# A change to a kernel

A Trainium2 kernel in Tile. Each change is traced through the code before it is run; then its result is given, and at the end why.

## The inputs

From the reference program:

~~~python
D_MODEL = 1024
BATCH = 1
SEQ = 256
DEPTH = 2
HEAD_DIM = 64
A_Q_HEADS = 8
A_KV_HEADS = 2
A_GROUP = A_Q_HEADS // A_KV_HEADS
WINDOW = 128
BLOCK = 128
ROPE_THETA = 500000.0
ROPE_DIM = HEAD_DIM // 4
A_WIDTH = A_Q_HEADS * HEAD_DIM
KV_WIDTH = A_KV_HEADS * HEAD_DIM
B_GROUPS = 8
B_GROUP_DIM = 64
B_WIDTH = B_GROUPS * B_GROUP_DIM
CHUNK = 128
EVEN_IN_WIDTH = A_WIDTH + 2 * KV_WIDTH + 2 * B_WIDTH
EVEN_MIX_WIDTH = A_WIDTH + B_WIDTH
POOL_WINDOWS = (2, 4, 8, 16)
POOL_GROUPS = len(POOL_WINDOWS)
POOL_WIDTH = D_MODEL
POOL_GROUP_DIM = POOL_WIDTH // POOL_GROUPS
MEM_LEN = 256
X_HEADS = 4
X_HEAD_DIM = D_MODEL // X_HEADS
N_EXPERTS = 16
N_EXPERT_GROUPS = 4
EXPERTS_PER_GROUP = N_EXPERTS // N_EXPERT_GROUPS
TOP_K = 2
D_EXPERT = D_MODEL // 2
ALPHA = (2.0 * DEPTH) ** 0.25
BETA = (8.0 * DEPTH) ** -0.25
LN_EPS = 1e-5
GRID_W = 64
CTX_LEN = 256
N_MIXERS = 3
Q_BLOCK = 128
ROPE_BASE = 10000.0
NORM_EPS = 1e-6
DIFF_DH = 64
DIFF_HEADS = D_MODEL // (2 * DIFF_DH)
def setup_inputs(seed=0):
    out = dict(first_inputs(seed))
    for name, value in second_inputs(seed + 1).items():
        if name != "x":
            out[name + "_2"] = value
    return out
def setup_inputs(seed=0):
    import zlib
    import numpy as np
    out = dict(_drawn_inputs(seed))
    spreads = {}
    factors = {'l0_sinks': 8.0,
     'l0_sgu_ln_b': 5.392,
     'ada_b_2': 3.25,
     'norm1_g_2': 8.0,
     'norm2_g_2': 6.848,
     'diff_q_norm_2': 8.0,
     'diff_k_norm_2': 8.0,
     'diff_lambda_q1_2': 64.0,
     'diff_lambda_k1_2': 64.0,
     'diff_lambda_q2_2': 8.0,
     'diff_lambda_k2_2': 8.0,
     'diff_subln_2': 8.0,
     'gqa_q_norm_2': 8.0,
     'gqa_k_norm_2': 8.0}
    for name, (base, spread) in spreads.items():
        noise = np.random.default_rng([zlib.crc32(name.encode()), seed]).standard_normal(out[name].shape)
        drawn = base * np.exp(spread * noise) if base else spread * noise
        out[name] = jnp.asarray(drawn.astype(out[name].dtype))
    for name, factor in factors.items():
        out[name] = (out[name] * factor).astype(out[name].dtype)
    return out
~~~

## The kernel

This version passes the check below. Parts that the changes do not touch are left out, as marked.

~~~python
import math
from contextlib import ExitStack
import numpy as np
import concourse.bass as bass
import concourse.tile as tile
from concourse import mybir
F32 = mybir.dt.float32
F32R = mybir.dt.float32r
I32 = mybir.dt.int32
AF = mybir.ActivationFunctionType
OP = mybir.AluOpType
AX = mybir.AxisListType.X
# ... lines 13 to 17 left out
SLOTS = 64
# ... lines 19 to 26 left out
def _axial(n_tokens, head_dim):
# ... lines 28 to 30 left out
    half = head_dim // 2
# ... lines 32 to 80 left out
        for nh in range(2):
# ... lines 82 to 109 left out
        for s, nm in enumerate("gb"):
# ... lines 111 to 132 left out
        for nm in ("gate", "up"):
# ... lines 134 to 176 left out
def _build(nc, tc, A, out, ctx, order, plan):
    V, S, T, G = nc.vector, nc.scalar, nc.tensor, nc.gpsimd
# ... lines 179 to 181 left out
    def big(shape, dt, nm):
        return bp.tile(shape, dt, tag="big", name=nm, bufs=8)
    def q4(shape, dt, nm):
        return bp.tile(shape, dt, tag="q4", name=nm, bufs=7)
    def s2(shape, dt, nm):
        return bp.tile(shape, dt, tag="s2", name=nm, bufs=8)
    def xt_(nm):
        return bp.tile([128, 1024], F32, tag="x", name=nm, bufs=4)
    def sm(n, nm, dt=F32):
        return sp.tile([128, n], dt, tag="sm" if n <= 8 else "sm2", name=nm, bufs=24 if n <= 8 else 12)
    def mm(shape, nm="mm", tag="A"):
        return pp.tile(shape, F32, tag=tag, name=nm, bufs=3)
    def tp(shape, nm="tp", tag="tp"):
        return pp.tile(shape, F32, tag=tag, name=nm, bufs=2 if tag == "tp" else 3)
# ... lines 196 to 198 left out
    ident = cst[:, C_ID:C_ID + 128]
# ... lines 200 to 202 left out
    def split(hi, lo, src, E=V, H=None):
        (H.tensor_copy if H else S.copy)(hi, src)
        E.tensor_sub(lo, src, hi.bitcast(F32))
# ... lines 206 to 213 left out
    class Stream:
        used, split, loaded, limit, lo, age, whole = 0, 0, 0, 2, (V, V), 0, 2
# ... lines 216 to 275 left out
    W.ready, W.raws, W.held = [], [], []
    def mm3(ps, sh, sl, mh, ml, start, stop_):
        T.matmul(ps, sh, mh, start=start, stop=False)
        T.matmul(ps, sh, ml, start=False, stop=False)
        T.matmul(ps, sl, mh, start=False, stop=stop_)
    def rsqrt(v, n, nm, V=V):
# ... lines 282 to 297 left out
    def tm_half(pss, ts_, xh, xl, halves, k0, nk, width=512):
# ... lines 299 to 306 left out
        pss = [mm([128, 512], f"{name}{t}", tag) for t in range(T_)]
# ... lines 308 to 315 left out
        ps = mm([128, 2, 256], nm)
# ... lines 317 to 362 left out
    def add_ln(idx, x_old, wname, xh, xl, nm, before, between, after, mid=None):
        gb = ln_gb(idx, nm)
        tt = big([128, 2, 1024], F32, nm + "tt")
        st = [sm(16, nm + "st") for _ in range(2)]
        pss, hs = ln_first(tt, st, x_old, wname, xh, xl, mid)
# ... lines 368 to 380 left out
    def ln_acc(tt, st, x_old, t, nh, ps, mid=None):
# ... lines 382 to 386 left out
    def ln_first(tt, st, x_old, wname, xh, xl, mid=None):
        pss = tm_w(wname, (0, 1), xh, xl, mid=mid)
        for t in range(2):
            ln_acc(tt, st, x_old, t, 0, pss[t])
        pss = [mm([128, 512], f"{wname}n{t}", "B") for t in range(2)]
# ... lines 392 to 394 left out
    def add_ln_router(l, x_old, wname, xh, xl, nm):
        gb = ln_gb(3 * l + 1, nm)
        tt = big([128, 2, 1024], F32, nm + "tt")
        st = [sm(16, nm + "st") for _ in range(2)]
        pss, hs = ln_first(tt, st, x_old, wname, xh, xl)
        zh, zl = big([128, 2, 1024], F32R, "zh"), big([128, 2, 1024], F32R, "zl")
# ... lines 401 to 403 left out
        def turn(t, kq):
            p = ps_T[t, kq] = tp([128, 4, 128])
            for i in range(4):
                k = 4 * kq + i
                T.transpose(p[:, i], tt[:, t, k * 128:(k + 1) * 128], ident)
        def turned(t, kq):
            split(th[:, 4 * kq:4 * kq + 4, t * 128:t * 128 + 128], tl[:, 4 * kq:4 * kq + 4, t * 128:t * 128 + 128],
                  ps_T.pop((t, kq)))
        def logits(t):
            for i, s in enumerate((th, tl)):
# ... lines 414 to 416 left out
        def unit(t):
# ... lines 418 to 420 left out
            S.copy(zh[:, t], tt[:, t])
        def rest():
            unit(1)
            for t in range(2):
                G.tensor_sub(zl[:, t], tt[:, t], zh[:, t].bitcast(F32))
            for t in range(2):
                for i, op in enumerate((OP.mult, OP.add)):
                    G.tensor_tensor(tt[:, t], tt[:, t], gb[:, i], op=op)
        ps_T = {}
        S.activation(gb, gb, AF.Copy, scale=ALPHA)
# ... lines 431 to 435 left out
        stats.append(ln_moments(nm, st[0]))
# ... lines 437 to 444 left out
        pl = mm([128, 2, 32], "logit", "B")
# ... lines 446 to 448 left out
        stats.append(ln_moments(nm, st[1]))
# ... lines 450 to 454 left out
        for t, (m, r) in enumerate(stats):
# ... lines 456 to 458 left out
        return tt, zh, zl, lg, rest
# ... lines 460 to 464 left out
    def ada_half(l, j, r, tag):
        w = W.get(f"ada{l}", 2 * j + r, True)
        if r == 0:
            ada_rows.append(mm([128, 512], "ada", tag))
        ps = ada_rows[0]
# ... lines 470 to 475 left out
        row = s2([128, 512], F32, "adar")
        S.copy(row, ps)
        def finish():
            p = mm([128, 4, 128], "adat", tag)
            for b in range(4):
                T.transpose(p[:, b], row[:, b * 128:b * 128 + 128], ident)
# ... lines 482 to 490 left out
        ada_ends.append(finish)
    def ada_gain(l, half):
        a = ada[l][:, 3 * half + 1]
        g = prm[:, (P_N1, P_N2)[half] + 8 * l:(P_N1, P_N2)[half] + 8 * l + 8]
        for c in range(2):
            V.scalar_tensor_tensor(a[:, c], a[:, c], 1.0, g, op0=OP.add, op1=OP.mult)
    def ada_gate(l, half, tag):
        p = mm([128, 128], "gT", tag)
        T.transpose(p[:16], ada[l][:, 3 * half + 2].rearrange("p x k -> p (x k)"), ident)
        gr = s2([128, 128], F32, "gr")
        V.tensor_copy(gr[:16], p[:16])
        G.dma_start(gscr[l][half], gr[:16])
    def gate_row(l, i, c):
        g = q4([128, 1024], F32, "gate") if i == 0 else big([128, 2, 1024], F32, "gate")[:, 0]
# ... lines 505 to 509 left out
    def ada_go(n=1, tag="A"):
# ... lines 511 to 521 left out
    def load_mem(E=V, H=None):
        h, l = big([128, 8, 256], F32R, "memTh"), big([128, 8, 256], F32R, "memTl")
        raw = W.get("memT", 0, True)
        for q in range(4):
            src = raw[q // 2][:, 512 * (q % 2):512 * (q % 2) + 512].rearrange("p (k c) -> p k c", k=2)
            split(h[:, 2 * q:2 * q + 2], l[:, 2 * q:2 * q + 2], src, E, H)
# ... lines 528 to 533 left out
    else:
        W.used = W.split = W.loaded = 1
# ... lines 536 to 539 left out
        for q in range(4):
            c = slice(512 * q, 512 * q + 512)
            nc.sync.dma_start(rx[:, c], A["xT"][:, c])
            nc.sync.dma_start(rwk[:, c], A["w_in0"][0][:, c])
        for q in range(4):
            d, c = (slice(None), slice(2 * q, 2 * q + 2)), slice(512 * (q % 2), 512 * (q % 2) + 512)
            split(xh[d], xl[d], rxv[d])
            hi, lo = wkv[q // 2]
            split(hi[:, c], lo[:, c], rwk[:, 512 * q:512 * q + 512])
    pkv = [mm([128, 256], f"pkv{t}", "B") for t in range(2)]
    tm_half(pkv, (0, 1), fmt(xh), fmt(xl), wkv, 0, 8, 256)
    W.load(2)
    nc.sync.dma_start(posi, A["pos"])
    nc.sync.dma_start(cst, A["cst"])
# ... lines 554 to 567 left out
    V.tensor_tensor(rc, rc, ang, op=OP.max)
# ... lines 569 to 571 left out
    V0 = s2([128, 2, 256], F32, "V0")
    qks = []
    for t in range(2):
        V0v = V0[:, t].rearrange("p (h d e) -> p h d e", h=2, d=2)
        vsrc = pkv[t][:, 128:].rearrange("p (h e) -> p h e", h=2)
        for d in range(2):
            S.copy(V0v[:, :, d], vsrc)
        qk = q4([128, 12, 64], F32, "qk")
        V.tensor_copy(qk[:, 8:10], pkv[t][:, :128].rearrange("p (h e) -> p h e", h=2))
        qks.append(qk)
    pq = tm_w("w_in0", (1, 2), fmt(xh), fmt(xl))
    msk = q4([128, 1024], F32, "msk")[:, :M_N]
    nc.sync.dma_start(msk, A["msk"])
    nc.sync.dma_start(prm, A["prm"])
    nc.sync.dma_start(rows, A["rows"][:, :R_LAM].to_broadcast([128, R_LAM]))
    kds = []
    for t in range(2):
        qk = qks[t]
        S.copy(qk[:, :8].rearrange("p h e -> p (h e)"), pq[t])
        cb = rc[:, 8 * t:8 * t + 8][:, None, :].to_broadcast([128, 10, 8])
        sb = rs[:, 8 * t:8 * t + 8][:, None, :].to_broadcast([128, 10, 8])
        ra, rb = s2([128, 10, 2, 8], F32, "ra"), s2([128, 10, 2, 8], F32, "rb")
# ... lines 594 to 598 left out
        kd = s2([128, 2, 2, 64], F32, "kd")
        for d in range(2):
            V.tensor_copy(kd[:, :, d], qk[:, 8:10])
        kds.append(kd)
    ug = q4([128, 2, 8, 64], F32, "ug")
    pbu = tm_w("w_in0", (3, 4), fmt(xh), fmt(xl))
    wg = q4([128, 8, 128], F32, "wg")
    nc.sync.dma_start(wg, A["sguwT"].rearrange("p (g t) -> p g t", g=8))
    rw = s2([128, 128], F32, "rwraw")
    nc.sync.dma_start(rw, A["router"])
    qkT = big([128, 6, 256], F32, "qkT")
    for t in range(2):
        for half in range(2):
            n = 4 if half == 0 else 2
            p = tp([128, 4, 128])
            for i in range(n):
                src = qks[t][:, 2 * i:2 * i + 2].rearrange("p h e -> p (h e)") if half == 0 else \
                    kds[t][:, i].rearrange("p d e -> p (d e)")
                T.transpose(p[:, i], src, ident)
            S.copy(qkT[:, 4 * half:4 * half + n, t * 128:(t + 1) * 128], p[:, :n])
# ... lines 619 to 622 left out
    for t in range(2):
        W_ = (1 + t) * 128
        Sc = big([128, 8, 256], F32, "Sc")
        for hp in range(4):
            ps = mm([128, 2, 256], "sc", "B")
            h0 = 4 * (hp // 2) + hp % 2
            b = slice((hp % 2) * 64, (hp % 2) * 64 + 64)
# ... lines 630 to 638 left out
        V.tensor_tensor(m, m, sink, op=OP.max)
# ... lines 640 to 644 left out
        Scs.append(Sc)
        dens.append((den, es))
# ... lines 647 to 652 left out
    vt = q4([128, 2, 8, 64], F32, "vt")
    trio = cp.tile([128, 2, 128], F32R, name="trio")
    S.copy(trio, msk[:, M_TRI:M_TRI + 256].rearrange("p (a b) -> p a b", a=2))
    rwhl, rwgb, raff = [], [], []
    for l in range(2):
        hl, gb = cp.tile([128, 8, 32], F32R, name=f"rwhl{l}"), s2([128, 8, 32], F32, "rwgb")
# ... lines 659 to 662 left out
        split(hl[:, :, :16], hl[:, :, 16:], gb[:, :, :16], G, G)
        rwhl.append(hl)
        rwgb.append(gb)
    def router_affine():
        for l in range(2):
            ps = mm([128, 32], "raff", "B")
# ... lines 669 to 673 left out
            raff.append(r)
# ... lines 675 to 683 left out
    def mem_k(l, j, kT):
        ps = fm_chunk(f"xk{l}", j, memh, meml, "memk")
        S.copy(kT[:, 2 * j:2 * j + 2], ps)
    def mem_v(l, nh, vm):
        pss = [mm([128, 512], f"memv{t}") for t in range(2)]
        for i in range(2):
# ... lines 690 to 692 left out
            if i == 1:
                for t in range(2):
                    S.copy(vm[:, t, nh * 512:nh * 512 + 512], pss[t])
# ... lines 696 to 703 left out
    vg = q4([128, 8, 2, 64], F32, "vg")
    units = [(0, 0, 0), (0, 1, 0), (1, 0, 0), (1, 0, 1), (1, 1, 0), (1, 1, 1)]
    PTs, po0 = {}, {}
    def turn0(u):
        t, kh, kc = units[u]
        p = tp([128, 4, 128])
        for i in range(4):
            T.transpose(p[:, i], Scs[t][:, kh * 4 + i, kc * 128:(kc + 1) * 128], ident)
        PTs[u] = s2([128, 4, 128], F32, "PT0")
        S.copy(PTs[u], p)
    def values0(u):
        t, kh, kc = units[u]
        if kc == 0:
            po0[t, kh] = mm([128, 4, 128], "a0", "B")
        po = po0[t, kh]
        T.matmul(po, V0[:, kc, kh * 128:(kh + 1) * 128], PTs[u], start=kc == 0, stop=kc == t)
        if kc == t:
            for o in range(2):
                b = slice(o * 64, o * 64 + 64)
                d = (b, slice(2 * kh, 2 * kh + 2), slice(t * 128, t * 128 + 128))
                split(mh[d], ml[d], po[b, o::2])
    def gate_norm():
# ... lines 726 to 729 left out
        V.tensor_reduce(mu, vf, axis=AX, op=OP.add)
        V.tensor_scalar_mul(mu, mu, 1.0 / 64)
        V.tensor_tensor(vf, vf, bc(mu), op=OP.subtract)
        sq = q4([128, 16, 64], F32, "sq")
        S.activation(sq, vf, AF.Square)
        yield
        V.tensor_reduce(var, sq, axis=AX, op=OP.add)
        V.tensor_scalar(var, var, 1.0 / 64, LN_EPS, op0=OP.mult, op1=OP.add)
        r = rsqrt(var, 16, "sgr")
        V.tensor_tensor(vf, vf, bc(r), op=OP.mult)
        yield
        V.tensor_tensor(vt, vt, gb(0), op=OP.mult)
# ... lines 742 to 749 left out
    sg_gb = q4([128, 2, 512], F32, "sggb")
    nc.sync.dma_start(sg_gb, A["sguln"].to_broadcast([128, 1024]).rearrange("p (a b) -> p a b", a=2))
# ... lines 752 to 758 left out
    for t in range(2):
        nc.sync.dma_start(x[t], A["x"][t])
# ... lines 761 to 769 left out
    pmx = [mm([128, 4, 2, 64], "pmx", "B") for _ in range(2)]
# ... lines 771 to 773 left out
    for t in range(2):
        for q in range(2):
            u = ug[:, t, 4 * q:4 * q + 4]
            tmp = s2([128, 4, 64], F32, "gtmp")
# ... lines 778 to 780 left out
    def gate_T():
        for t in range(2):
            p = tp([128, 4, 128])
            uf = ug[:, t].rearrange("p g c -> p (g c)")
            for i in range(4):
                T.transpose(p[:, i], uf[:, i * 128:(i + 1) * 128], ident)
            d = (slice(None), slice(4, 8), slice(t * 128, t * 128 + 128))
            split(mh[d], ml[d], p)
    V.memset(csil, 0.0)
    S.activation(csil[:, :, :2], prm[:, P_C:P_C + 16].rearrange("p (k c) -> p k c", c=2), AF.Silu)
    def cross(l, x, xh, xl, kT, vm, mid):
        qT = big([128, 8, 256], F32, "xqT")
        for j in range(4):
            ps = fm_chunk(f"xq{l}", j, xh, xl, "xq")
            S.copy(qT[:, 2 * j:2 * j + 2], ps)
# ... lines 796 to 799 left out
        for t in range(2):
            ts_ = slice(t * 128, t * 128 + 128)
            mx, sums = sm(4, "xmx"), sm(4, "xsum")
            for hp in range(2):
                ps = mm([128, 2, 256], "xs", "B")
# ... lines 805 to 810 left out
                P = Ps[t, hp] = s2([128, 2, 256], F32, "xP")
# ... lines 812 to 820 left out
        for t in range(2):
            ts_ = slice(t * 128, t * 128 + 128)
            for hp in range(2):
                p = tp([128, 2, 2, 128])
                for mc in range(2):
                    for i in range(2):
                        T.transpose(p[:, mc, i], Ps[t, hp][:, i, mc * 128:mc * 128 + 128], ident)
                for mc in range(2):
                    (S.copy if mc else V.tensor_copy)(PT[:, mc, 2 * hp:2 * hp + 2, ts_], p[:, mc])
        W.ahead()
        oh, ol = big([128, 8, 256], F32R, "xoh"), big([128, 8, 256], F32R, "xol")
        for h in range(4):
            ps = mm([128, 2, 256], "xo", "B")
# ... lines 834 to 837 left out
            split(oh[:, 2 * h:2 * h + 2], ol[:, 2 * h:2 * h + 2], ps)
        return add_ln_router(l, x, f"xo{l}", fmt(oh), fmt(ol), f"ln2_{l}")
    def exp_exact(e, d, n):
        kf, r, p, sc = (sm(n, "ex" + c) for c in "krps")
        V.tensor_scalar(kf, d, 1.44269504088896341, 12582912.0, op0=OP.mult, op1=OP.add)
# ... lines 843 to 848 left out
        V.tensor_scalar(sc.bitcast(I32), kf, 127.0, 8388608.0, op0=OP.add, op1=OP.mult)
        V.scalar_tensor_tensor(e, p, 1.0, sc, op0=OP.add, op1=OP.mult)
    def gather(l, k, ps, zh, zl, P, dst):
        ks = slice(k * 128, k * 128 + 128)
        for i, z in enumerate((zh, zl)):
            for t in range(2):
                T.matmul(ps, z[:, t, ks], P[:, t], start=i + t == 0, stop=i + t == 2)
        c = P_LN + 16 * (3 * l + 1) + k
        S.activation(dst, ps, AF.Identity, scale=prm[:, c:c + 1], bias=prm[:, c + 8:c + 9])
    def route(l, x):
        tt, zh, zl, lg, rest = x
# ... lines 860 to 866 left out
        V.tensor_reduce(mx, r3(lg), axis=AX, op=OP.max)
# ... lines 868 to 872 left out
        V.tensor_reduce(den, r3(e), axis=AX, op=OP.add)
        V.reciprocal(den, den)
        V.tensor_tensor(r3(sc), r3(e), b16(den), op=OP.mult)
        V.tensor_tensor(r3(bi), r3(sc), rows[:, None, R_BIAS:R_BIAS + 16].to_broadcast([128, 2, 16]), op=OP.add)
        ada_go(2)
        gt, eq = s2([128, 8, 4, 4], F32, "rgt"), s2([128, 8, 4, 4], F32, "req")
# ... lines 879 to 881 left out
        V.tensor_tensor(gt, b_o, b_s, op=OP.is_gt)
        V.tensor_tensor(eq, b_o, b_s, op=OP.is_equal)
        V.tensor_tensor(eq, eq, tri4, op=OP.mult)
        V.tensor_tensor(gt, gt, eq, op=OP.add)
        rank, sel, bs, gs = sm(32, "rank"), sm(32, "sel"), sm(32, "bs"), sm(8, "gs")
        V.tensor_reduce(g4(rank), gt, axis=AX, op=OP.add)
        V.tensor_scalar(sel, rank, 2.0, None, op0=OP.is_lt)
        V.tensor_tensor(bs, bi, sel, op=OP.mult)
        V.tensor_reduce(gs, g4(bs), axis=AX, op=OP.add)
        gm, ge, gsel = sm(2, "gm"), sm(8, "ge"), sm(8, "gsel", F32R)
        gs2, ge2, gsel2 = (a.rearrange("p (t g) -> p t g", t=2) for a in (gs, ge, gsel))
        b4 = lambda a: a[:, :, None].to_broadcast([128, 2, 4])
        V.tensor_reduce(gm, gs2, axis=AX, op=OP.max)
        for t in range(2):
            V.scalar_tensor_tensor(ge2[:, t], gs2[:, t], gm[:, t:t + 1], cst[:, C_DESC:C_DESC + 4],
                                   op0=OP.is_equal, op1=OP.mult)
        V.tensor_reduce(gm, ge2, axis=AX, op=OP.max)
        V.tensor_tensor(gsel2, ge2, b4(gm), op=OP.is_equal)
        W.limit = 0
        esel = sm(32, "esel", F32R)
        V.tensor_tensor(g4(esel), g4(sel), gsel.bitcast(F32)[:, :, None].to_broadcast([128, 8, 4]), op=OP.mult)
        pos = mm([128, 32], "pos", "B")
        tri, one = trio[:, 0], trio[:, 1]
        T.matmul(pos[:, :16], tri, esel[:, :16], start=True, stop=True)
        T.matmul(pos[:, 16:], one, esel[:, :16], start=True, stop=False)
        T.matmul(pos[:, 16:], tri, esel[:, 16:], start=False, stop=True)
        tot = mm([128, 16], "tot", "A")
        for t in range(2):
            T.matmul(tot, one, esel[:, 16 * t:16 * t + 16], start=t == 0, stop=t == 1)
        eself = esel.bitcast(F32)
        ofi, ofint = sm(1, "ofi"), cp.tile([128, 1], I32, name=f"ofint{l}")
        V.tensor_reduce(ofi, tot, axis=AX, op=OP.max)
        V.tensor_scalar(ofint, ofi, SLOTS + 0.5, None, op0=OP.is_gt)
        pm = sm(32, "posm")
        V.scalar_tensor_tensor(pm, pos, 1.0, eself, op0=OP.add, op1=OP.mult)
        ada_end()
        Pm = [q4([128, 2, 512], F32R, "Pm") for _ in range(2)]
        for h in range(2):
            for t in range(2):
                e0 = 16 * t + 8 * h
                V.tensor_tensor(Pm[h][:, t].rearrange("p (e s) -> p e s", e=8),
                                iota[:, None, :SLOTS].to_broadcast([128, 8, SLOTS]),
                                pm[:, e0:e0 + 8][:, :, None].to_broadcast([128, 8, SLOTS]), op=OP.is_equal)
        def weights():
            comb, cd = sm(32, "comb"), sm(2, "cd")
            V.tensor_tensor(comb, sc, eself, op=OP.mult)
            V.tensor_reduce(cd, r3(comb), axis=AX, op=OP.add)
# ... lines 929 to 934 stand in the diff
            for k in ks:
                gather(l, k, mm([128, 512], "gat", tags[k % 2]), zh, zl, Pm[h], xg[h][k // 4][:, k % 4])
        W.limit = 2
        W.load(len(order))
        gather_half(0, range(8))
        return xg, gather_half, Pm, comb, tt
    def hidden_T(hm):
        p = tp([128, 4, 128])
        for i in range(4):
            T.transpose(p[:, i], hm[:, i * 128:(i + 1) * 128], ident)
        hT = s2([128, 4, 128], F32, "hT")
        S.copy(hT, p)
        return hT
    def gated(pg, pu, cgc):
        sg, hm = s2([128, 512], F32, "sg"), s2([128, 512], F32, "hm")
        S.activation(sg, pg, AF.Silu)
        V.scalar_tensor_tensor(hm, pu, cgc, sg, op0=OP.mult, op1=OP.mult)
        return hm
    def out_split(po):
        oh, ol = q4([128, 1024], F32R, "oh"), q4([128, 1024], F32R, "ol")
        for nh in range(2):
            c = slice(nh * 512, nh * 512 + 512)
            split(oh[:, c], ol[:, c], po[nh])
        return oh, ol
    def scatter(oh, ol, lhs, tt, t, tags=("tp", "B")):
        for nh in range(2):
            c = slice(nh * 512, nh * 512 + 512)
            ps = tp([128, 512], "sct", tags[nh])
            T.matmul(ps, lhs, oh[:, c], start=True, stop=False)
            T.matmul(ps, lhs, ol[:, c], start=False, stop=True)
            V.tensor_add(tt[:, t, c], tt[:, t, c], ps)
    def overflow(l, ofint, pm, weights, tt, zh, zl):
        if plan:
            return
        v0 = nc.values_load(ofint[:1, 0:1], min_val=0, max_val=1)
        with tc.If(v0 > 0):
            comb = weights()
            both = s2([128, 16, 4], F32, "both")
            for i, s in enumerate((pm, comb)):
                V.tensor_copy(both[:, :, 2 * i:2 * i + 2], s.rearrange("p (t e) -> p e t", t=2))
            G.dma_start(lists[l].rearrange("a p c -> p a c"), both.rearrange("p (a s) c -> p a (s c)", s=2))
            with tc.For_i(0, 8, 1) as pair:
                px = sm(8, "px")
                nc.sync.dma_start(px, lists[l][bass.ds(pair, 1)].rearrange("a p c -> (a p) c"))
                for s in range(2):
                    for r in range(2):
                        beyond(l, pair, s, px[:, 4 * s:4 * s + 4], SLOTS + 128 * r, tt, zh, zl)
    def beyond(l, pair, half, px, first, tt, zh, zl):
        ps_, P2 = sm(2, "ps"), s2([128, 2, 128], F32R, "P2")
        V.tensor_scalar_add(ps_, px[:, :2], -float(first))
        for t in range(2):
            V.tensor_scalar(P2[:, t], iota, ps_[:, t:t + 1], None, op0=OP.is_equal)
        x2 = q4([128, 8, 128], F32, "x2")
        for k in range(8):
            gather(l, k, mm([128, 512], "gat", "B")[:, :128], zh, zl, P2, x2[:, k])
        pc2 = mm([128, 4], "pc2", "B")
        for t in range(2):
            T.matmul(pc2[:, :1], P2[:, t].bitcast(F32), px[:, 2 + t:3 + t], start=t == 0, stop=t == 1)
        cg2 = sm(1, "cg2")
        V.tensor_copy(cg2, pc2[:, :1])
        p = tp([128, 4, 128])
        for t in range(2):
            T.transpose(p[:, t], P2[:, t].bitcast(F32), ident)
        PT2 = s2([128, 2, 128], F32R, "PT2")
        S.copy(PT2, p[:, :2])
        def chunk(nm, c):
            d = raw2[c % 2]
            nc.sync.dma_start(d, A[f"{nm}{l}"][bass.ds(pair, 1), c, :, 1024 * half:1024 * half + 1024]
                              .rearrange("a p n -> (a p) n"))
            return d
        both = big([128, 2, 1024], F32, "raw2")
        raw2 = both[:, 0], both[:, 1]
        pss = []
        for nm in ("gate", "up"):
            ps = mm([128, 512], "p" + nm[0])
            for c in range(4):
                w = chunk(nm, c)
                for kk in range(2):
                    k = 2 * c + kk
                    T.matmul(ps, x2[:, k], w[:, kk * 512:kk * 512 + 512], start=k == 0, stop=k == 7)
            pss.append(ps)
        hT = hidden_T(gated(*pss, cg2))
        po = [mm([128, 512], f"po{nh}", "B") for nh in range(2)]
        for k in range(4):
            w = chunk("down", k)
            for nh in range(2):
                T.matmul(po[nh], hT[:, k], w[:, nh * 512:nh * 512 + 512], start=k == 0, stop=k == 3)
        oh, ol = out_split(po)
        for t in range(2):
            scatter(oh, ol, PT2[:, t], tt, t)
    def moe(l, x, hooks):
        xg, gather_half, Pm, comb, tt = route(l, x)
        PT = [q4([128, 4, 2, 128], F32R, "PmT") for _ in range(2)]
        hm, hT, o = {}, {}, {}
        def first(p, nm):
            ps = mm([128, 512], "p" + nm[0])
            h, b = divmod(p, 4)
            for c in range(4):
                w = W.get(f"{nm}{l}", (p, c), True)
                for kk in range(2):
                    k = 2 * c + kk
                    for s in range(2):
                        T.matmul(ps[64 * s:64 * s + 64], xg[h][k // 4][:, k % 4, 128 * b + 64 * s:128 * b + 64 * s + 64],
                                 w[s][:, kk * 512:kk * 512 + 512], start=k == 0, stop=k == 7)
                W.load(len(order))
            return ps
        def down(p, hT):
            po = [mm([128, 512], f"po{nh}", "B") for nh in range(2)]
            for k in range(4):
                w = W.get(f"down{l}", (p, k), True)
                for nh in range(2):
                    for s in range(2):
                        T.matmul(po[nh][64 * s:64 * s + 64], hT[:, k, 64 * s:64 * s + 64],
                                 w[s][:, nh * 512:nh * 512 + 512], start=k == 0, stop=k == 3)
                W.load(len(order))
            return out_split(po)
        def back(p, t, *tags):
            scatter(*o[p], PT[p // 4][:, p % 4, t], tt, t, *tags)
        W.spare.update(big=1)
        for p in range(9):
            if p == 4:
                W.spare["big"] = 3
            if p == 8:
                W.spare.update(w=0, big=0, x=1 - l, q=1 - l)
                W.lo = V, G
            if p < 8:
                pg = first(p, "gate")
            if p == 0:
                gather_half(1, range(4), "BB")
                pc = mm([128, 128], "pc", "B")
                for q in range(8):
                    for t in range(2):
                        T.matmul(pc[:, 16 * q:16 * q + 16], Pm[q // 4][:, t, 128 * (q % 4):128 * (q % 4) + 128].bitcast(F32),
                                 comb[:, 16 * t:16 * t + 16], start=t == 0, stop=t == 1)
                cg = cp.tile([128, 8], F32, name=f"cg{l}")
                for s in range(2):
                    V.tensor_copy(cg[64 * s:64 * s + 64], pc[64 * s:64 * s + 64, s:s + 127:18])
            else:
                hT[p - 1] = hidden_T(hm.pop(p - 1))
            if p > 1:
                back(p - 2, 0)
            if p < 8:
                pu = first(p, "up")
                hm[p] = gated(pg, pu, cg[:, p:p + 1])
            if p == 0:
                gather_half(1, range(4, 8), "BB")
                for h in range(2):
                    for t in range(2):
                        ps = tp([128, 4, 128])
                        for i in range(4):
                            T.transpose(ps[:, i], Pm[h][:, t, i * 128:i * 128 + 128].bitcast(F32), ident)
                        S.copy(PT[h][:, :, t], ps)
# ... lines 1087 to 1090 left out
            if p:
                o[p - 1] = down(p - 1, hT.pop(p - 1))
# ... lines 1093 to 1110 left out
    last, tt = moe(0, x, {8: lambda: next(mk)})
# ... lines 1112 to 1128 left out
    G.dma_start(band.rearrange("p a b c -> p (a b c)"), A["band"].bitcast(F32R))
    invc = q4([128, 4, 256], F32, "invc")
    G.dma_start(invc, A["invc"].rearrange("p (g t) -> p g t", g=4))
    hh, hl = big([128, 2, 1024], F32R, "h1h"), big([128, 2, 1024], F32R, "h1l")
    for nh in range(2):
        pss = tm_w("w_in1", (2 * nh, 2 * nh + 1), fmt(xh), fmt(xl), tag="AB"[nh])
        for t in range(2):
            c = slice(nh * 512, nh * 512 + 512)
            split(hh[:, t, c], hl[:, t, c], pss[t])
# ... lines 1138 to 1141 left out
    def pool_out(g):
        split(ph[:, 2 * g:2 * g + 2], pl_[:, 2 * g:2 * g + 2], pfs[g])
    for g in range(4):
        ps = mm([128, 2, 256], "pool", "AB"[g % 2])
        for i in range(2):
            c = slice((2 * g + i) * 128, (2 * g + i) * 128 + 128)
# ... lines 1148 to 1152 left out
        pf = s2([128, 2, 256], F32, "pf")
        V.tensor_tensor(pf, ps, invc[:, g][:, None, :].to_broadcast([128, 2, 256]), op=OP.mult)
        pfs.append(pf)
# ... lines 1156 to 1163 left out
        ps = mm([128, 2, 256], "mapd")
# ... lines 1165 to 1187 left out
    def lhs_of(hT):
        return tuple((lambda k, t, h=h: h[k // 4][:, k % 4, t * 128:(t + 1) * 128]) for h in hT)
    def square_sum(ss, t, hf=None):
        junk = s2([128, 512], F32, "junk")
        for h in ((0, 1) if hf is None else (hf,)):
            S.activation(junk, xs4[t][:, 512 * h:512 * h + 512], AF.Square, accum_out=ss[:, t, h:h + 1])
    def rms_r(ss, xc, nm, E=V):
# ... lines 1195 to 1198 left out
    def rms_z(ss, xc, nm, E=V):
        r = rms_r(ss, xc, nm, E)
        z = []
        for t in range(2):
            zt = q4([128, 1024], F32, nm + "z")
            E.tensor_scalar_mul(zt, xs4[2 * xc + t], r[:, t:t + 1])
            z.append(zt)
# ... lines 1206 to 1209 left out
    def rms_steps(l, half, xc, hT, z):
        sA, sB = 3 * half + 1, 3 * half
        for kp in range(4):
            p = tp([128, 2, 2, 128])
            for i in range(2):
                for t in range(2):
                    c = (2 * kp + i) * 128
                    T.transpose(p[:, i, t], z[t][:, c:c + 128], ident)
            f = s2([128, 2, 256], F32, "hf")
# ... lines 1219 to 1222 left out
            d = (slice(None), slice(2 * kp % 4, 2 * kp % 4 + 2), slice(256 * xc, 256 * xc + 256))
            V.tensor_copy(hT[0][kp // 2][d], f)
            V.tensor_sub(hT[1][kp // 2][d], f, hT[0][kp // 2][d].bitcast(F32))
            yield
    def rms_tile(l, half, hT, ss, t):
        v, z = sm(1, "rtv"), q4([128, 1024], F32, "rtz")
# ... lines 1229 to 1232 left out
        a = ada[l][:, 3 * half:3 * half + 2, 0]
        for kp in range(4):
            p, f = tp([128, 2, 128]), s2([128, 2, 128], F32, "hf")
            for i in range(2):
                c = (2 * kp + i) * 128
                T.transpose(p[:, i], z[:, c:c + 128], ident)
# ... lines 1239 to 1241 left out
            d = (slice(None), slice(2 * kp % 4, 2 * kp % 4 + 2), slice(t * 128, t * 128 + 128))
            V.tensor_copy(hT[0][kp // 2][d], f)
            V.tensor_sub(hT[1][kp // 2][d], f, hT[0][kp // 2][d].bitcast(F32))
        yield
    def rope_tables(name, dh, off, E=V):
        n = dh // 4
        raw = s2([128, 2, 2, dh], F32, "rtraw")
        G.dma_start(raw.rearrange("p a b c -> p (a b c)"), A[name])
        gains = s2([128, 2, dh], F32, "gains")
        G.dma_start(gains.rearrange("p a b -> p (a b)"), A["rows"][:, off:off + 2 * dh].to_broadcast([128, 2 * dh]))
        yield
        tabs = []
        both = q4([128, 2, 2, 2, 128], F32, "tb") if dh == 128 else None
        for i in range(2):
            tb = bp.tile([128, 2, 2, dh], F32, tag="tb", name="tb", bufs=2) if dh == 64 else both[:, i]
# ... lines 1257 to 1263 left out
            tabs.append(tb)
        yield tabs
    def rotate(qs, nt, nh, t0, dh, tb, E=V):
        n = dh // 4
        sq = s2([128, 512], F32, "rot")[:, :nt * nh * dh].rearrange("p (t h d) -> p t h d", t=nt, h=nh)
# ... lines 1269 to 1276 left out
    def residual(ps, t, nh, gate, ss=None, E=V):
        c = slice(512 * nh, 512 * nh + 512)
        tmp = s2([128, 512], F32, "rtmp")
        V.tensor_tensor(tmp, ps, gate[t // 2][:, c], op=OP.mult)
# ... lines 1281 to 1286 left out
    def lambda_():
        lt, ls = s2([128, 2, 64], F32, "lt"), sm(2, "ls")
        lr = s2([128, 4, 64], F32, "lr4")
        G.dma_start(lr, A["rows"][:, R_LAM:R_LAM + 256].to_broadcast([128, 256]).rearrange("p (a b) -> p a b", b=64))
        V.tensor_tensor(lt, lr[:, 0:2], lr[:, 2:4], op=OP.mult)
        V.tensor_reduce(ls, lt, axis=AX, op=OP.add)
# ... lines 1293 to 1296 left out
    class Quarter:
        def __init__(self, qd):
            self.qd, self.w, self.ps, self.todo = qd, {}, {}, []
            self.T = [[q4([128, 2, 512], F32R, f"d{a}T")] for a in "qk"]
            if qd == 2:
                lo = [wp.tile([128, 1024], F32R, tag=t, name=t, bufs=6) for t in ("wh", "wl")]
            else:
                both = big([128, 2, 1024], F32R, "dlo")
                lo = both[:, 0], both[:, 1]
            for i in range(2):
                self.T[i].append(lo[i].rearrange("p (h t) -> p h t", h=2))
            self.v = q4([128, 4, 256], F32, "dv")
            self.rq, self.ss = sm(16, "drq"), {}
        def half(self, part, xc, t, last):
# ... lines 1311 to 1315 left out
            for i, (hi, lo) in enumerate(self.w[part]):
                for kk in range(4):
                    k, c = 4 * i + kk, slice(kk * 256, kk * 256 + 256)
# ... lines 1319 to 1326 left out
        def end(self, part, xc, ps):
            if part == 2:
                S.copy(self.v[:, 2 * xc:2 * xc + 2], ps)
                return
            qs, sq = s2([128, 2, 4, 64], F32, "qs"), s2([128, 512], F32, "qsq")
            S.copy(qs.rearrange("p t h d -> p t (h d)"), ps)
# ... lines 1333 to 1341 left out
            self.todo.append([0, part, xc, qs, r if part else None])
# ... lines 1343 to 1348 left out
        def turn(self, age=0):
            self.scale(2 * age)
            while self.todo and self.todo[0][0] >= age * (1 + self.todo[0][1]):
                _, part, xc, qs, _ = self.todo.pop(0)
                p = tp([128, 2, 2, 128])
                qf = qs.rearrange("p t (h m) d -> p t h (m d)", h=2)
                for h in range(2):
                    for t in range(2):
                        T.transpose(p[:, h, t], qf[:, t, h], ident)
# ... lines 1358 to 1363 left out
                else:
                    split(hi, lo, p)
    class Unit:
        po, rs, os = {}, {}, []
# ... lines 1368 to 1370 left out
        def scores(self):
# ... lines 1372 to 1375 left out
            pss = [mm([128, 512], "dsc", "B")[:, :n] for _ in range(2)]
            for m, ps in enumerate(pss):
                b = slice(64 * m, 64 * m + 64)
# ... lines 1379 to 1384 left out
            for m in range(2):
                P = s2([128, 512], F32, "dP")
                S.activation(P[:, :n], pss[m], AF.Exp, bias=mx[:, m:m + 1], scale=rq[:, m:m + 1],
                             accum_out=self.sums[:, m:m + 1])
                self.P.append(P)
# ... lines 1390 to 1398 left out
        def turn(self):
            p = tp([128, 4, 128])
            for kc in range(self.nk):
                T.transpose(p[:, kc], self.P[0][:, kc * 128:(kc + 1) * 128], ident)
            S.copy(self.P[1][:, :self.nk * 128], p[:, :self.nk].rearrange("p a b -> p (a b)"))
        def values(self):
            key = self.Q.qd, self.h
            if key not in self.po:
                self.po[key] = mm([128, 4, 128], "po2")
            po = self.po[key]
            for kc in range(self.nk):
                T.matmul(po[:, self.ti], self.P[1][:, kc * 128:(kc + 1) * 128],
                         self.Q.v[:, self.k0 + kc, self.h * 128:self.h * 128 + 128],
                         start=kc == 0, stop=kc == self.nk - 1)
            if self.ti == 1:
                g = self.finish(self.po.pop(key), self.rs.pop(key))
                next(g)
                self.os.append(g)
        def finish(self, po, rs):
            b4 = lambda a: a[:, :, None].to_broadcast([128, 4, 128])
            os_, sq, ss = q4([128, 4, 128], F32, "os"), s2([128, 4, 128], F32, "osq"), sm(4, "oss")
            V.tensor_tensor(os_, po, b4(rs), op=OP.mult)
# ... lines 1421 to 1428 left out
            p = tp([128, 4, 128])
            for t in range(4):
                T.transpose(p[:, t], os_[:, t], ident)
# ... lines 1432 to 1441 left out
    def swiglu(l, xcs, hT, fills, end, hooks={}):
        nt = 2 * len(xcs)
        n = 128 * nt
        tiles = order4[-nt:]
# ... lines 1446 to 1451 left out
        def products(ps, hi, lo, cs):
            for k in range(8):
                c = slice(k * 128, k * 128 + 128)
                h_, l_ = (h[k // 4][:, k % 4, cs] for h in hT)
# ... lines 1456 to 1458 left out
        def chunk(j, first=None):
            w = W.get(f"gu{l}", j)
            pss = [mm([128, 512], "fg"), mm([128, 512], "fu")]
            if first is None:
                for ps, (hi, lo) in zip(pss, w):
                    products(ps, hi, lo, slice(0, n))
            else:
                for ps, (hi, lo) in zip(pss, w):
                    products(ps, hi, lo, slice(256, 512))
                first()
                for ps, (hi, lo) in zip(pss, w):
                    products(ps, hi, lo, slice(0, 256))
            W.ahead()
            sg = s2([128, 512], F32, "fsg")
            S.activation(sg[:, :n], pss[0][:, :n], AF.Silu)
            V.tensor_tensor(sg[:, :n], pss[1][:, :n], sg[:, :n], op=OP.mult)
            hd = hid[j] = q4([128, 2, 512], F32R, "hid")
            split(hd[:, 0, :n], hd[:, 1, :n], sg[:, :n])
        def down_half(ps, t, j, half, i0, i1):
            hi, lo = half
            ts_ = slice(t * 128, t * 128 + 128)
            for i in range(2):
                c = slice(i * 512, i * 512 + 512)
                mm3(ps, hid[j + i][:, 0, ts_], hid[j + i][:, 1, ts_], hi[:, c], lo[:, c],
                    i == 0 and i0, i == 1 and i1)
        chunk(0, fills)
        ada_step()
        chunk(1)
        ada_end()
        gate = {xc: gate_row(l, 1, xc) for xc in xcs}
        k0 = 0
        for b, nk in enumerate(FFN_BLOCKS):
            for j in range(k0 + 1 + (b == 0), k0 + nk + (b < 3)):
                chunk(j)
                if l == 0 and j in (5, 11, 17):
                    ada_go(2, "B")
            if b < 3:
                for nh in range(2):
                    pss = {t: mm([128, 512], "fd", "B" if i < 3 else "A") for i, t in enumerate(tiles)}
# ... lines 1498 to 1502 left out
                    for t in tiles:
                        residual(pss[t], t, nh, gate)
# ... lines 1505 to 1510 left out
        for n, (t, nh) in enumerate(last):
# ... lines 1512 to 1515 left out
            for i, h in enumerate(hs[nh]):
                down_half(ps, t, k0 + 2 * i, h, i == 0, i == nk // 2 - 1)
            end(ps, t, nh, gate)
    hT = Lh = Ll = None
    Qs, oTs = [], {}
    def context_rows():
        W.spare["x"] = 1
        lambda_()
        for t in range(2):
            xs4[2 + t] = xt_(f"c{t}")
            G.dma_start(xs4[2 + t], A["ctx"][t])
    def context_start():
        nonlocal hT, Lh, Ll, tabs
# ... lines 1529 to 1538 left out
        hT = hT_tiles("h0")
        Lh, Ll = lhs_of(hT)
        rms_T(0, 0, 1, hT, z)
        Qs.append(Quarter(0))
        W.lo = G, G
        gb5.append(ln_gb(5, "ln3_1"))
# ... lines 1545 to 1547 left out
    last, tt = moe(1, x, {1: context_rows, **{p: lambda: next(cs) for p in (4, 5, 6, 8)}})
# ... lines 1549 to 1576 left out
        S.activation(zx[t], xs4[t], AF.Square, accum_out=ss[:, t:t + 1])
# ... lines 1578 to 1638 left out
        ps = mm([128, 512], "dout")
# ... lines 1640 to 1653 left out
    gate = [gate_row(0, 0, c) for c in range(2)]
# ... lines 1655 to 1665 left out
    hT = None
    pss = {}
    for i, t in enumerate(order4):
        for nh, (hi, lo) in enumerate(hs):
# ... lines 1670 to 1677 left out
    hT = hT_tiles("f0")
# ... lines 1679 to 1702 left out
    def context_T():
# ... lines 1704 to 1708 left out
        hT = hT2
# ... lines 1710 to 1736 left out
        ps = mm([128, 512], "gkv", "B")
# ... lines 1738 to 1770 left out
    gate = [gate_row(1, 0, 0)]
# ... lines 1772 to 1811 left out
    def g_scores(u):
        kv, t, hq = u // 8, u // 4 % 2, u % 4
        ps = mm([128, 512], "gsc", "B")
# ... lines 1815 to 1817 left out
        V.tensor_reduce(m, ps, axis=AX, op=OP.max)
        V.scalar_tensor_tensor(m, m, -1.0, r, op0=OP.mult, op1=OP.mult)
        P = s2([128, 512], F32, "gP")
        S.activation(P, ps, AF.Exp, bias=m, scale=r, accum_out=s)
# ... lines 1822 to 1826 left out
    def g_turn(u):
# ... lines 1828 to 1830 left out
        P, _ = Pg.pop(u)
# ... lines 1832 to 1835 left out
    def g_values(b):
        kv, t = divmod(b, 2)
        po = mm([128, 4, 128], "gpo")
# ... lines 1839 to 1867 left out
    pss = [mm([128, 512], "gout") for _ in range(2)]
# ... lines 1869 to 1876 left out
    hT = hT_tiles("f1")
    rT = [rms_tile(1, 1, hT, ss, t) for t in range(2)]
    for t in range(2):
        ps = mm([128, 512], "gout", "B")
# ... lines 1881 to 1893 left out
def kernel(**inputs):
# ... lines 1895 to 1898 left out
    A = {n: nc.dram_tensor(n, a.shape, mybir.dt.from_np(a.dtype), kind="ExternalInput").ap()
# ... lines 1900 to 1905 left out
~~~

## The check

Each version is built for the chip and then run in the instruction-level simulator with its race detector on. The run must end, and the outputs must be finite and agree with the reference within bounds. A version can fail by a data race, a semaphore race, a deadlock, NaN or inf, wrong values, a read of memory that it has not written, or a refusal by the build. The simulator fills memory that was never written with NaN and refuses most reads of bytes that still belong to an earlier tile. Tile gives a tile its slot at its first write; tiles of one tag take their slots in the order in which the code first writes them, while other ready work may be reordered; a deadlock over slots is found when the kernel is built. The race detector takes semaphore waits and drains, with what follows from them, as order. Queue order serves between TensorE's matmuls and transposes, except in the row-tile case below; on another engine it does not order a compute instruction's write after an earlier compute instruction's read, whatever the distance. It also counts as data races, when nothing orders them, two engines on one PSUM bank and 32-partition quadrant, reads included; two matmuls from different row tiles of one tiling mode into one bank and quadrant; and two Pool instructions in which different Q7 cores both read or both write the same 16 partitions, the cores being counted from each operand's start partition. A wait on an engine's compute instruction covers its earlier compute instructions. Most reads of SBUF or PSUM bytes last written under another tensor's name are refused, padding included.

## Change 1, to the kernel above

~~~diff
--- before.py
+++ after.py
@@ -929,6 +929,7 @@
             V.reciprocal(cd, cd)
             V.tensor_tensor(r3(comb), r3(comb), b16(cd), op=OP.mult)
             return comb
+        overflow(l, ofint, pm, weights, tt, zh, zl)
         comb = weights()
         xg = [[big([128, 4, 512], F32, "xg") for _ in range(2)] for _ in range(2)]
         def gather_half(h, ks, tags="AB"):
~~~

### Trace

1. The diff has one hunk with one added line in `route`: `overflow(l, ofint, pm, weights, tt, zh, zl)`, after `def weights()` and before `comb = weights()` and the `xg` tiles. When `plan` is false it adds a register load from `ofint`, a `tc.If`, a `tc.For_i` of 8 trips, tiles of tags `sm`, `sm2`, `s2`, `q4`, `big`, PSUM tags A, B and `tp`, the DRAM buffer `lists[l]`, and additions into `tt`.

2. Was `overflow` already called elsewhere? `ofint` is a local of `route` and is not among `return xg, gather_half, Pm, comb, tt`. After its creation, every line of `route` is printed, with the diff's context. No other call stands there, so scatter cannot add an overflow contribution twice.

3. Are the arguments written first? `ofint` is written by `V.tensor_scalar(ofint, ofi, SLOTS + 0.5, ...)` over 128 partitions, giving 0 or 1 as I32, inside `min_val=0, max_val=1`. `pm` is written by the `scalar_tensor_tensor`. `weights` reads `sc` and `esel`, both written. `zh`, `zl` and `tt` come from `add_ln_router`; `rest` is bound in `route`, but its call is in left-out lines. The unchanged `gather_half(0, range(8))` reads `zl`, and every printed line between the new call and it lacks `rest()`, so the call must come earlier. Thus `tt` already carries gain and bias when scatter would add.

4. Is the branch taken? The version before has only 64 slots per expert (8 experts times 64 make the 512 columns of `Pm`). A token ranked beyond 64 would match no slot and be lost. 256 tokens times 2 choices over 16 experts average 32. Passing without the overflow path suggests that `ofi` stays at or below 64 and `v0` is 0, though the counts themselves cannot be formed. With `v0` 0 only the load, compare and join run; the body must still build.

5. Can the build find PSUM slots? The `tp` tag has 2 banks, A has 3, B has 3: eight in all. `pos` and `tot` have their last readers, `pm` and `ofi`, before the call, and `ada_end()` stands before it too. In `beyond`, B serves one gather bank at a time, then `pc2`, later two `po`; A serves `pg` and `pu`. `out_split` reads both `po` before `scatter` takes one `tp` and one B bank. No tag exceeds its count.

6. Can the SBUF tags deadlock? `q4` has 7: `Pm` holds 2, then `x2` 1, later `oh` and `ol` 2, making 5 at most from the printed lines. `big` has 8: `tt`, `zh`, `zl` hold 3 and `raw2` one; the four `xg` are first written afterwards, and even together these are 8. `s2` has 8: `both`, `P2`, `PT2`, `sg`, `hm`, `hT` make 6. In `sm2`, `pm`, `sc`, `esel` and `comb` fit 12. No printed line between `W.limit = 0` and the call asks the stream for weights; the stream's class body is left out, so slots that it already holds cannot be counted.

7. Do the four calls per trip rotate safely? Trip 0 loads `px` from `lists[l][0]` as 128 by 8; s=0 takes columns 0:4, s=1 columns 4:8. The write packs `(a s) c` into 8 columns per pair, so they agree. Firsts are 64 and 192, covering ranks 64 to 319, past 256 tokens. A middle trip, 4, reads experts 8 and 9; trip 7 reads 14 and 15. `raw2` is one tile with two halves reused by parity; Tile supplies its dependences.

8. Are operands legal? `P2.bitcast(F32)` with F32 `px` is an fp32 matmul. `x2[:, k]` is 128 by 128 against 512 columns, one bank as the Trainium skill's PSUM page limits. Gpsimd issues only the `lists` DMA between SBUF and DRAM. All evacuations are on vector or scalar.

9. Is there a new race? `comb` inside the branch is its own tile from `weights()`, and the later `comb = weights()` writes another. The branch's `tt` additions precede `back`'s additions on the same accesses, and Tile orders both sides of the `If`. `values_load` reads after the write of `ofint` through Tile's dependence.

10. The riskiest addition is the branch's slots amid weight tiles held by the stream; the printed totals fit. With no overflow the output keeps its values; with overflow the path adds the missing tokens. A pass is the likelier outcome, with a slot deadlock as the residual risk.

Verdict before the run: it passes the check (chance of passing: 75 in 100).

### Result

The version deadlocked.

~~~text
DeadlockException: Deadlock detected!
Tile x2_2216 (needed by I-2186, BassTileConditionalBlock from kernel.py::971) is waiting for a slot of tag 'q4' of pool 'big' (bufs=7); only 4 of that tag's slots are held (by Pm_2166, Pm_2167, spare_2118, spare_2119), but this control-flow block can't start until as many are free as its body uses.
If the tiles on a line above must be live at the same time, raise bufs= for their tag or give some of them another tag.
  line 1903, in kernel: with tile.TileContext(nc) as tc:
~~~

## Trying a fix

The message says that `x2_2216`, of tag `q4` with `bufs=7`, cannot be placed for block I-2186. Four slots are held: `Pm_2166`, `Pm_2167`, `spare_2118` and `spare_2119`. Three are free, so the block asks for more. Step 6 counted one pass as `x2`, `oh` and `ol` and left out the spares. One trip holds four unrolled calls of `beyond`, hence 12 `q4` tiles, whose rotation likely overlaps passes. The added call of `overflow` stands after the writes of `Pm`, whose readers follow the branch, so waiting frees nothing. A repair has to bound the body at three slots and leave room: one set of tiles per trip does the first, and writing `Pm` after the branch gives five free slots. `raw2` repeats the pattern in tag `big`, four tiles per trip, so it joins the shared set.

~~~diff
--- before.py
+++ after.py
@@ -916,11 +916,4 @@
         V.scalar_tensor_tensor(pm, pos, 1.0, eself, op0=OP.add, op1=OP.mult)
         ada_end()
-        Pm = [q4([128, 2, 512], F32R, "Pm") for _ in range(2)]
-        for h in range(2):
-            for t in range(2):
-                e0 = 16 * t + 8 * h
-                V.tensor_tensor(Pm[h][:, t].rearrange("p (e s) -> p e s", e=8),
-                                iota[:, None, :SLOTS].to_broadcast([128, 8, SLOTS]),
-                                pm[:, e0:e0 + 8][:, :, None].to_broadcast([128, 8, SLOTS]), op=OP.is_equal)
         def weights():
             comb, cd = sm(32, "comb"), sm(2, "cd")
@@ -931,4 +924,11 @@
             return comb
         overflow(l, ofint, pm, weights, tt, zh, zl)
+        Pm = [q4([128, 2, 512], F32R, "Pm") for _ in range(2)]
+        for h in range(2):
+            for t in range(2):
+                e0 = 16 * t + 8 * h
+                V.tensor_tensor(Pm[h][:, t].rearrange("p (e s) -> p e s", e=8),
+                                iota[:, None, :SLOTS].to_broadcast([128, 8, SLOTS]),
+                                pm[:, e0:e0 + 8][:, :, None].to_broadcast([128, 8, SLOTS]), op=OP.is_equal)
         comb = weights()
         xg = [[big([128, 4, 512], F32, "xg") for _ in range(2)] for _ in range(2)]
@@ -952,6 +952,6 @@
         V.scalar_tensor_tensor(hm, pu, cgc, sg, op0=OP.mult, op1=OP.mult)
         return hm
-    def out_split(po):
-        oh, ol = q4([128, 1024], F32R, "oh"), q4([128, 1024], F32R, "ol")
+    def out_split(po, room=None):
+        oh, ol = room or (q4([128, 1024], F32R, "oh"), q4([128, 1024], F32R, "ol"))
         for nh in range(2):
             c = slice(nh * 512, nh * 512 + 512)
@@ -978,13 +978,15 @@
                 px = sm(8, "px")
                 nc.sync.dma_start(px, lists[l][bass.ds(pair, 1)].rearrange("a p c -> (a p) c"))
+                room = (q4([128, 8, 128], F32, "x2"), q4([128, 1024], F32R, "oh"),
+                        q4([128, 1024], F32R, "ol"), big([128, 2, 1024], F32, "raw2"))
                 for s in range(2):
                     for r in range(2):
-                        beyond(l, pair, s, px[:, 4 * s:4 * s + 4], SLOTS + 128 * r, tt, zh, zl)
-    def beyond(l, pair, half, px, first, tt, zh, zl):
+                        beyond(l, pair, s, px[:, 4 * s:4 * s + 4], SLOTS + 128 * r, tt, zh, zl, room)
+    def beyond(l, pair, half, px, first, tt, zh, zl, room):
         ps_, P2 = sm(2, "ps"), s2([128, 2, 128], F32R, "P2")
         V.tensor_scalar_add(ps_, px[:, :2], -float(first))
         for t in range(2):
             V.tensor_scalar(P2[:, t], iota, ps_[:, t:t + 1], None, op0=OP.is_equal)
-        x2 = q4([128, 8, 128], F32, "x2")
+        x2, oh, ol, both = room
         for k in range(8):
             gather(l, k, mm([128, 512], "gat", "B")[:, :128], zh, zl, P2, x2[:, k])
@@ -1004,5 +1006,4 @@
                               .rearrange("a p n -> (a p) n"))
             return d
-        both = big([128, 2, 1024], F32, "raw2")
         raw2 = both[:, 0], both[:, 1]
         pss = []
@@ -1021,5 +1022,5 @@
             for nh in range(2):
                 T.matmul(po[nh], hT[:, k], w[:, nh * 512:nh * 512 + 512], start=k == 0, stop=k == 3)
-        oh, ol = out_split(po)
+        out_split(po, (oh, ol))
         for t in range(2):
             scatter(oh, ol, PT2[:, t], tt, t)
~~~

The body now names three `q4` tiles per trip, and with two spares held five slots are free, so `x2` fits under any way of counting. `Pm` follows the branch and takes two of them. Reuse across the four calls is ordered by Tile. The risk is a tag that this message hides, `s2` or `big`, since weights that the stream holds in `big` are not printed, or more spares at `l` = 1. These weigh moderately. Chance of passing: 72 in 100.

The patched version passed the check.

The run confirms that the patched version builds and passes, though it was not run on a chip. The patch cures the fault for the check. Bounding the body at three slots is not shown to be something a repair "has to" do: the shared tiles and the later `Pm` were not tried apart, nor was the `raw2` hunk. The lines that make the two `spare` tiles are left out, so the try's count of five free slots takes it from the message that exactly these two stay held. Given up is overlap between the four calls on `x2`, `oh`, `ol` and `raw2`.

## Why change 1 failed

The rule that decides is in the message: the block "can't start until as many are free as its body uses". It agrees with Tile's rule that an `If` is scheduled as a discrete unit. A demand of three would have fitted, so the block was charged more than one call's peak, likely all seven slots; neither the message nor the passing run gives the figure. Before the change no printed line called `overflow`, so its body claimed nothing. Whether the branch runs on the test's inputs is not shown, so its arithmetic counts as not run.

On a chip. The build stops while the instructions are being ordered, so no program exists and nothing reaches a chip.

The trace in hindsight. Step 6 went wrong at "making 5 at most". It counted the live peak of one call, although step 7 itself counted four calls per trip. Steps 5 and 10 rest on the same live counting, and so do step 6's `big` and `s2` totals: over the four calls the failing body makes four `raw2` tiles and twenty-one `s2` tiles, not one and six. The patched version still makes those twenty-one against eight slots and passes, so a total above `bufs` is not itself a fault; what counts is whether the slots asked for can come free before the block.

Step 6 also left the stream's holdings open. Even with the two spares a live count gives seven of seven, so the missing piece was the block's demand, not the spares alone. Step 2 had rightly found that no other call is printed: the body's slot demand had no printed evidence of ever having been built.

To carry over. When a Tile `If` block is inserted, count for each tag every tile that its body makes, over all unrolled calls and up to the tag's `bufs`, against the slots left by tiles that were made before the block and are still used in it or after it. This count is a cautious bound, since the exact charge is not printed. A live peak of one call is not enough.
